# A change to a kernel

A Trainium2 kernel in raw Bass. Each change is traced through the code before it is run; then its result is given, and at the end why.

## The inputs

From the reference program:

~~~python
D_MODEL = 1024
BATCH = 1
SEQ = 512
DEPTH = 1
CHUNK = 64
GROUP_W = 512
N_GROUPS = 3
D_MIX = N_GROUPS * GROUP_W
H_A = 4
DH_A = GROUP_W // H_A
CONV_K = 4
POOL_WINDOWS = (2, 4, 8, 16)
N_POOL = len(POOL_WINDOWS)
DC_B = GROUP_W // N_POOL
H_C = 4
DH_C = GROUP_W // H_C
N_MEM = 256
EPS = 1e-6
_SIZES = (2 * GROUP_W, GROUP_W, GROUP_W, GROUP_W, 2 * H_A, GROUP_W, GROUP_W, GROUP_W, GROUP_W)
N_IN = sum(_SIZES)
_OFFS = tuple(int(v) for v in np.cumsum(_SIZES)[:-1])
SG_CHUNK = 128
SG_WIDTH = D_MODEL
SG_GROUPS = 8
SG_GROUP_DIM = SG_WIDTH // SG_GROUPS
GLA_HEADS = 4
GLA_KEY_DIM = D_MODEL // 2
GLA_VAL_DIM = D_MODEL
GLA_HEAD_K = GLA_KEY_DIM // GLA_HEADS
GLA_HEAD_V = GLA_VAL_DIM // GLA_HEADS
GLA_GATE_RANK = 16
GLA_GATE_TEMP = 16.0
GLA_CHUNK = 64
D_FF = 4 * D_MODEL
LN_EPS = 1e-5
DEEPNORM_ALPHA = (2.0 * DEPTH) ** 0.25
DEEPNORM_BETA = (8.0 * DEPTH) ** -0.25
D_IN = sum(SPLITS)
SPLIT_POINTS = [int(s) for s in np.cumsum(SPLITS)[:-1]]
def setup_inputs(seed=0):
    out = dict(first_inputs(seed))
    for name, value in second_inputs(seed + 1).items():
        if name != "x":
            out[name + "_2"] = value
    return out
def setup_inputs(seed=0):
    import zlib
    import numpy as np
    out = dict(_drawn_inputs(seed))
    spreads = {}
    factors = {'conv_b': 8.0,
     'mem_norm_g': 8.0,
     'b_in_2': 6.169,
     'sg_ln_g_2': 53.465,
     'sg_ln_b_2': 200.0,
     'sg_b_s_2': 6.223,
     'gla_w_gate2_2': 3.219,
     'gla_b_gate_2': 7.963,
     'gla_norm_g_2': 6.806,
     'ln1_b_2': 2.818,
     'ln2_b_2': 2.738,
     'pool_scale': 2.736,
     'mlstm_norm_g': 2.744}
    for name, (base, spread) in spreads.items():
        noise = np.random.default_rng([zlib.crc32(name.encode()), seed]).standard_normal(out[name].shape)
        drawn = base * np.exp(spread * noise) if base else spread * noise
        out[name] = __import__('jax').numpy.asarray(drawn.astype(out[name].dtype))
    for name, factor in factors.items():
        out[name] = (out[name] * factor).astype(out[name].dtype)
    return out
~~~

## The kernel

This version passes the check below. Parts that the changes do not touch are left out, as marked.

~~~python
import numpy as np
P = 128
S = 512
D = 1024
TT = S // P
KC = D // P
NMEM = 256
MT = NMEM // P
H = 4
GW = 512
RMS_EPS = 1e-6
LN_EPS = 1e-5
SCALE = float(P) ** -0.5
ALPHA = 2.0 ** 0.25
TEMP = 16
# ... lines 16 to 20 left out
K1 = 1024
# ... lines 22 to 37 left out
PAIRS = 8
P1, P5, P6, P2, P7, P3, P4 = range(7)
FF1_PRODUCTS = 7 * (PAIRS - 1)
# ... lines 41 to 77 left out
def two_blocks(nc, a, out, x1_spill, m_spill, s_spill):
# ... lines 79 to 96 left out
    def at(name, shape, offset, dt=f32):
        return nc.alloc_sbuf_tensor_at(name, shape, dt, offset=offset)
# ... lines 99 to 103 left out
    RAW = [place(f"w_raw{i}", [P, 2048]) for i in range(2)]
    WH = [place(f"w_hi{i}", [P, 2048], f32r) for i in range(2)]
    WL = [place(f"w_lo{i}", [P, 2048], f32r) for i in range(2)]
    XS = top[0]
    top[0] += 32 * K1
    TURNED = top[0]
    TH = place("act_t_hi", [P, KC, S], f32r)
    TL = place("act_t_lo", [P, KC, S], f32r)
    A = top[0]
# ... lines 113 to 124 left out
    SSQ = place("mean_squares", [P, 16])
    RST = place("rstd", [P, 16])
# ... lines 127 to 239 left out
    STATE = at("gla_state", [P, H, 256], A + 80 * K1)
    OJ = at("gla_o", [P, D], A + 84 * K1)
    L1G = at("ln1_g_all", [P, D], A + 72 * K1)
    F1 = at("ff_hidden", [P, 8, 2048], A + 16 * K1)
# ... lines 244 to 257 stand in the diff
    C1, C5, CU = [at(f"ff1_part{i}", [P, 512], XS + 2 * K1 * i) for i in range(3)]
    UPH = [at(f"w_ff1_hi{i}", [P, 4, 256], o, f32r) for i, o in
           enumerate((base + 16 * K1, base + 20 * K1, base + 24 * K1, base + 28 * K1, A + 80 * K1))]
    UPL = [at(f"w_ff1_lo{i}", [P, 4, 256], o, f32r) for i, o in
# ... lines 262 to 265 left out
    MH = [WH[0], at("w_hi3", [P, 2048], XS, f32r), WH[1]]
    ML_ = [WL[0], at("w_lo3", [P, 2048], XS + 8 * K1, f32r), WL[1]]
    MRAW = [at("w_raw2", [P, 2048], TURNED), RAW[0], RAW[1], at("w_raw3", [P, 2048], TURNED + 8 * K1)]
# ... lines 269 to 276 left out
    C_NORM, C_MEMN, C_CW, C_CB, C_MN, C_PS = 0, 8, 16, 48, 56, 60
# ... lines 278 to 282 left out
    with ctx:
# ... lines 284 to 287 left out
        w_hi, w_lo, w_used = sem("w_hi_done"), sem("w_lo_done"), sem("w_block_used")
# ... lines 289 to 291 left out
        own_lo = sem("w_lo_of_first_ff1_block")
# ... lines 293 to 296 left out
        w2_loaded, w2_hi, w2_lo = sem("w_ff1_block1_loaded"), sem("w_ff1_block1_hi"), sem("w_ff1_block1_lo")
        up_sum, up_hi, up_lo = sem("w_ff1_sums"), sem("w_ff1_hi"), sem("w_ff1_lo")
        h1_hi, h1_lo, left_sum, left_hi_done, left_lo_done = (sem(s) for s in ("h1_t_hi", "h1_t_lo", "h1_sums", "h1_sums_hi", "h1_sums_lo"))
        ff1_product, part_copied, parts_added, last_relu = (sem("ff1_" + s) for s in
# ... lines 301 to 304 left out
        bank_free = [sem(f"bank_free{b}") for b in range(8)]
# ... lines 306 to 341 left out
        turn, uses, block_done = {}, [0] * 8, {}
# ... lines 343 to 346 left out
        def free(ins, key):
            ins.then_inc(bank_free[turn[key][0]], 1)
        def drained(eng, key):
            b, u = turn[key]
            eng.wait_ge(bank_free[b], u + 1)
# ... lines 352 to 360 left out
        def tile_of(j):
            return slice(j * P, j * P + P)
        ff1_0 = first["ff1"]
        HI_0, LO_0 = len(blocks), len(blocks) - 1
# ... lines 365 to 458 left out
        wo2_done = {}
# ... lines 460 to 465 left out
        def wo2_left_of(i):
            if i in (P5, P6):
                return OSUM[:, :, :]
            return m_quadrant(*{P1: (0, 0), P2: (0, 1), P3: (0, 1), P7: (0, 0), P4: (1, 1)}[i])
        def vo_key(i, t):
            return ("vo", i // 7, VO_FIRST.get(i % 7, i % 7), t)
        up = a["w_ff1_2"][0].rearrange("(k c p) (q n f) -> q k n p c f", p=P, k=2, n=2, f=256)
        QUAD_IN = {P1: (0, 0), P2: (1, 0), P3: (1, 1)}
        SUM_OF = {P5: 1, P6: 2, P7: 3, P4: 4}
        def up_raw_tile(k, n):
            return RAW[n][:, 1024 * k:1024 * (k + 1)].rearrange("p (c f) -> p c f", c=4)
        def up_place(i):
            return up_raw_tile(*{P1: (0, 0), P5: (0, 1), P6: (0, 1), P2: (1, 0), P7: (0, 0), P3: (1, 1), P4: (1, 0)}[i])
# ... lines 479 to 488 stand in the diff
        def ff1_quadrant(q, m, n):
            return F1[:, q, :].rearrange("p (n t m c) -> p n t m c", n=2, t=2, m=2)[:, n, :, m, :]
        def two(t):
            return t.rearrange("p (t c) -> p t c", t=2)
# ... lines 493 to 500 left out
        def _(pe):
            n_used = [0]
            def take(b, key):
                turn[key] = (b, uses[b])
                if uses[b]:
                    pe.wait_ge(bank_free[b], uses[b])
# ... lines 507 to 514 left out
            def fm_block(n, xh, xl, between=None, chunk_ready=None):
                wh, wlo = weights(n, (WH, WL))
                pe.wait_ge(w_lo, n + 1)
# ... lines 518 to 563 left out
            def fm_block_by_halves(n, name, done, turns):
                wh, wlo = weights(n, (WH, WL))
                pe.wait_ge(w_lo, n + 1)
# ... lines 567 to 588 left out
            def tm_block(n, g, groups, lhs, tiles=TT, between=None):
                wh, wlo = weights(n, (WH, WL))
                by_halves = blocks[n][1] == "vm"
                if not by_halves:
                    pe.wait_ge(w_lo, n + 1)
                for j in range(tiles):
# ... lines 595 to 597 left out
                    for kk in range(4):
                        if by_halves and j == 0 and kk == 0: pe.wait_ge(w0_lo, n + 2)
                        if by_halves and j == 0 and kk == 2: pe.wait_ge(w_lo, n + 1)
# ... lines 601 to 853 left out
            def w_out_products():
                block_w = {n: (WH[slot_of(n)], WL[slot_of(n)]) for n in range(WO, WO + 4)}
                sum_w = {i: (WH[s], WL[s]) for i, s in WO_SLOT.items()}
                pe.wait_ge(w_lo, WO + 1)
                wo_product(0, block_w[WO], 2, begin=True, part=True)
                wo_done[M1] = (vo_first, 8)
                pe.wait_ge(w_lo, WO + 2)
                wo_done[M2] = wo_product(1, block_w[WO + 1], 2, onto=(vo_copied, 7))
                pe.wait_ge(w_lo, WO + 3)
# ... lines 863 to 872 left out
                pe.wait_ge(w_lo, WO + 4)
# ... lines 874 to 881 left out
            def wo2_product(i, between=None):
                wh, wl = (four_chunks(t) for t in wo2_right(i))
                lh, ll = wo2_left(i)
                pe.wait_ge(vo_lo, WO2_SPLITS + WO2_RIGHT.index(i) + 1)
                pe.wait_ge(x_lo, E_WO2 + WO2_LEFT.index(i) + 1)
# ... lines 887 to 931 left out
            for n in range(ff1_0):
# ... lines 933 to 952 left out
                elif n == GATES:
                    fm_block(n, TH, TL, lambda: thin(0, "thin_gates"), lambda k: drained(pe, ("xT", k)))
# ... lines 955 to 963 left out
            slot_before.update({WO + 2: block_done[WO - 1], Q: wo_done[M7], Q + 1: block_done[Q], GATES + 2: vo_done[M2], GATES + 3: vo_done[M3], GATES + 4: vo_done[M7], GATES + 5: vo_done[M4],
                                Q + 2: vo_done[V2_], Q + 3: vo_done[V3], Q + 4: vo_done[V7], Q + 5: vo_done[V4]})
            for i, before in {M1: block_done[GATES - 1], M2: block_done[GATES], M5: block_done[GATES + 1], M3: vo_done[M5],
                              M6: block_done[GATES + 2], M7: vo_done[M6], M4: block_done[GATES + 3],
                              V1: wo_done[M4], V2_: vo_done[V1], V5: block_done[Q + 1], V3: vo_done[V5],
                              V6: block_done[Q + 2], V7: vo_done[V6], V4: block_done[Q + 3]}.items():
                slot_before["vo", i] = before
            def ff1_pair_by_halves(turns):
                pair = weights(ff1_0, (WH, WL)), tuple(t[:, :].rearrange("p (k c) -> p k c", k=KC) for t in (W2H, W2L))
# ... lines 973 to 988 stand in the diff
                                    turn_row("h1T", h1_done, turns[b, t, k])
                            if half:
# ... lines 991 to 997 stand in the diff
                dst = ff1_bank(q, i)
# ... lines 999 to 1007 stand in the diff
                    pe.wait_ge(bank_free[b], uses[b])
                if q > 2:
                    if i == P1: pe.wait_ge(last_relu, q - 2)
                    if i == P5: pe.wait_ge(parts_added, 3 * (q - 2))
                if i == P6: pe.wait_ge(part_copied, 3 * (q - 1) + 1)
                if i == P7: pe.wait_ge(part_copied, 3 * (q - 1) + 3)
                if i == P3: pe.wait_ge(part_copied, 3 * (q - 1) + 2)
                if i == P4: pe.wait_ge(parts_added, 3 * (q - 1) + 2)
                new = i in (P1, P5, P2)
# ... lines 1017 to 1020 left out
                last.then_inc(ff1_product, 1)
# ... lines 1022 to 1041 left out
            def product_ready(p):
                pe.wait_ge(w_lo, LO_0 + p + 1)
# ... lines 1044 to 1060 left out
        def _(act):
# ... lines 1062 to 1066 left out
            def split(n, loads=0, more=0):
                w = blocks[n][2].shape[1] * blocks[n][2].shape[2]
                act.wait_ge(*((vm0_loaded, 16) if n == first["vm"] else (w_loaded[n % 2], loads + 16 * (n // 2 + 1 - (n % 2 == 0 and n > 2)))))
                if n >= 2 and slot_of(n) != 2:
                    s, v = slot_before.get(n, block_done.get(n - 2))
                    act.wait_ge(s, more + v)
                c0 = w // 2 if n in (1, 2, 3, GATES) else 0
                if c0 and n != 1:
                    act.activation(WH[n % 2][:, 0:c0], raw_of(n)[:, 0:c0], ACT.Copy).then_inc(w_half_hi, 1)
                act.activation(WH[slot_of(n)][:, c0:w], raw_of(n)[:, c0:w], ACT.Copy).then_inc(w_hi, 1)
# ... lines 1077 to 1101 left out
            def vo_first_copies():
                act.wait_ge(vo_first, 2)
                for t in range(2):
                    b = bank[VO_BANK[M1] + t]
                    act.activation(V[:, 2 + t, :, 0:P], quarters(b[:, :]), ACT.Copy).then_inc(vo_copied, 1)
                    act.activation(O[:, t, :], b[:, :], ACT.Copy, scale=-1.0).then_inc(vo_copied, 1)
                    act.activation(O[:, 2 + t, :], b[:, :], ACT.Copy, scale=-1.0).then_inc(vo_copied, 1)
# ... lines 1109 to 1134 left out
            def mean_squares(dst, src, c, before=0):
                if before:
                    act.wait_ge(squared, before)
                act.activation(dst, src, ACT.Square, scale=1 / 32, accum_out=SSQ[:, c:c + 1]).then_inc(squared, 1)
# ... lines 1139 to 1143 left out
            def mem_values_scaled():
                for j in range(MT):
                    drained(act, ("tm", first["vm"], j))
                    act.wait_ge(rstd_done, TT + j + 1)
                    act.activation(VM[:, j, :], VM[:, j, :], ACT.Copy, scale=RST[:, j:j + 1]).then_inc(vm_scaled, 1)
# ... lines 1149 to 1198 left out
            def squares_o(j):
                if j:
                    full(act, ("oT", j - 1, 1))
                for h in range(H):
                    b = full(act, ("o2", j, h // 2))
                    act.activation(OJ[:, h * DV:h * DV + DV], b[:, (h % 2) * DV:(h % 2 + 1) * DV], ACT.Square,
                                   scale=1 / 16, accum_out=SSQ[:, 10 + h:11 + h]).then_inc(squared, 1)
# ... lines 1206 to 1213 left out
            def side(n):
# ... lines 1215 to 1268 left out
                if n == GO - 3:
                    act.wait_ge(lv_qk, LAST_LEVEL + 6)
                    act.activation(ETOT[:, :], CUM[:, :].rearrange("p (c t) -> p c t", t=P)[:, :, P - 1], ACT.Exp,
                                   scale=1 / TEMP).then_inc(etot_done, 1)
                    act.activation(EE[:, :], CUM[:, :], ACT.Exp, scale=1 / TEMP).then_inc(qc_exp, 1)
                if n == GO - 2:
                    act.wait_ge(kd_arg, 1)
                    act.activation(EE[:, :], EE[:, :], ACT.Exp, scale=1 / TEMP).then_inc(kd_exp, 1)
# ... lines 1277 to 1288 left out
            def up_hi_of(g):
                q, i = 1 + g // 7, g % 7
                if i in QUAD_IN:
                    k, n = QUAD_IN[i]
                    act.wait_ge(up_raw[k][n], 16 * q)
                else:
                    act.wait_ge(up_sum, 4 * (q - 1) + SUM_OF[i])
                if g >= FF1_SLOTS:
                    act.wait_ge(ff1_product, g - FF1_SLOTS + 1)
                else:
                    act.wait_ge(*(block_done[ff1_0 + 1] if g == 4 else wo2_done[P4 if g < 2 else P7]))
                act.activation(UPH[g % FF1_SLOTS][:, :, :], up_place(i), ACT.Copy).then_inc(up_hi, 1)
            def drain(n):
# ... lines 1302 to 1311 left out
                if name in ("q", "k"):
                    c0 = 4 if name == "k" else 0
                    for key, c in fm:
                        b = full(act, key)
                        act.activation(QK[:, c0 + c, :], b[:, :], ACT.Identity, bias=col(C_CB + c0 + c),
                                       scale=col(C_CW + 24 + c0 + c)).then_inc(conv_first, 1)
# ... lines 1318 to 1358 left out
            def wo2_right_hi(i):
# ... lines 1360 to 1362 left out
                else:
                    act.wait_ge(quad_sum[WO2_QUEUE[r]], 16 * {P5: 1, P6: 2, P4: 3, P7: 1}[i])
# ... lines 1365 to 1370 left out
                if i == P2: act.wait_ge(*block_done[ff1_0 - 2])
                if i == P6: act.wait_ge(*block_done[ff1_0 - 1])
                if i == P7: act.wait_ge(*wo2_done[P1])
                if i == P4: act.wait_ge(*wo2_done[P2])
                act.activation(wo2_right(i)[0][:, :], ORAW[r][:, :], ACT.Copy).then_inc(vo_hi, 1)
            def wo2_left_hi_of(i):
                if i == P1: act.wait_ge(m_ready, 4)
                if i == P2:
                    act.wait_ge(m_ready, KC)
                    act.wait_ge(*block_done[ff1_0 - 1])
                if i in (P5, P6, P3, P7): act.wait_ge(vo_sum, WO2_SUMS + (P5, P6, P3, P7).index(i) + 1)
                if i == P3: act.wait_ge(*wo2_done[P1])
                if i == P4: act.wait_ge(vo_lo, WO2_SPLITS + WO2_RIGHT.index(P7) + 1)
                act.activation(wo2_left(i)[0][:, :, :], wo2_left_of(i), ACT.Copy).then_inc(x_hi, 1)
            def w_out2_operands():
# ... lines 1386 to 1409 stand in the diff
                act.activation(RES[:, j, :], RES[:, j, :], ACT.Identity, bias=NMR[:, j:j + 1],
                               scale=RST[:, j:j + 1]).then_inc(h1_done, 1)
            def h1_rows_hi(j):
                b = full(act, ("h1T", j, 0))
                for c in range(4):
                    ins = act.activation(H1T[:, c, tile_of(j)], b[:, tile_of(c)], ACT.Identity, bias=col(C_L1B + c), scale=col(C_L1G + c))
                free(ins, ("h1T", j, 0))
                for half in range(2):
                    drained(act, ("h1T", j, half))
                    c = slice(4 * half, 4 * half + 4)
                    act.activation(TH[:, c, tile_of(j)], H1T[:, c, tile_of(j)], ACT.Copy).then_inc(h1_hi, 1)
# ... lines 1421 to 1424 left out
            def wo_split(i, before):
# ... lines 1426 to 1428 left out
                act.activation(WH[WO_SLOT[i]][:, :], raw[:, :], ACT.Copy).then_inc(vo_hi, 1)
# ... lines 1430 to 1475 left out
            def mem_chunks_hi(c0, c1, s):
                act.wait_ge(memt_in[s], 16)
                for c in range(c0, c1):
                    act.activation(MEMH[:, c, :], MEMT[:, c, :], ACT.Copy, scale=col(C_MEMN + c)).then_inc(t_hi, 1)
            act.wait_ge(w0_loaded[0], 16)
            act.activation(WH[0][:, 0:512], RAW[0][:, 0:512], ACT.Copy).then_inc(w0_hi, 1)
# ... lines 1482 to 1484 left out
            act.activation(WH[0][:, 512:1024], RAW[0][:, 512:1024], ACT.Copy).then_inc(w_hi, 1)
            mem_chunks_hi(2, 4, 1)
            act.wait_ge(w1_loaded, 16)
            act.activation(WH[1][:, 0:1024], RAW[1][:, 0:1024], ACT.Copy).then_inc(w_half_hi, 1)
            act.wait_ge(w_loaded[0], 16)
            act.activation(WH[0][:, 1024:], RAW[0][:, 1024:], ACT.Copy).then_inc(w0_hi, 1)
# ... lines 1491 to 1514 left out
            def left_sum_hi(dst, src, need):
                act.wait_ge(left_sum, need)
                act.activation(dst, src, ACT.Copy).then_inc(left_hi_done, 1)
# ... lines 1518 to 1523 left out
            def right_hi(p):
                i, s = divmod(p, QUADS)
                if i in (M1, M3, M2):
                    act.wait_ge(quad_raw[s], 16 * (VO_LOADS[s] + 1 + (M1, M3, M2).index(i)))
                else:
                    act.wait_ge(quad_sum[s], 16 * (VO_ADDS[s] + 1 + (M5, M6, M4, M7).index(i)))
                if p == 0: act.wait_ge(ff1_product, FF1_PRODUCTS - 2)
                if p == 1: act.wait_ge(parts_added, 3 * (PAIRS - 1))
                if p == 2: act.wait_ge(ff1_product, FF1_PRODUCTS)
                if p >= 3: slot_left(p)
                act.activation(MH[split_slot(p)][:, :], MRAW[s][:, :], ACT.Copy).then_inc(w_hi, 1)
            def left_hi(p):
                i, s = divmod(p, QUADS)
                if i == M1: act.wait_ge(f1_done, 8 * s + 4)
                if i == M5: act.wait_ge(hidden_diff, s + 1)
                if i == M6: act.wait_ge(hidden_sums, s + 1)
                if i == M3: act.wait_ge(hidden_sums, QUADS + s + 1)
                if i == M7: act.wait_ge(hidden_sums, 2 * QUADS + s + 1)
                if p == 0: act.wait_ge(ff1_product, FF1_PRODUCTS - 5)
                if p == 1: act.wait_ge(ff1_product, FF1_PRODUCTS - 4)
                if p == 2: act.wait_ge(ff1_product, FF1_PRODUCTS)
                if p >= 3: slot_left(p)
                act.activation(MXH[split_slot(p)], left_of(i, s), ACT.Copy).then_inc(x_hi, 1)
            def part_copy(q, i):
                act.wait_ge(ff1_product, 7 * (q - 1) + i + 1)
                if q > 1 and i == P1: act.wait_ge(parts_added, 3 * (q - 1))
                act.activation({P1: C1, P5: C5, P6: CU}[i][:, :], ff1_bank(q, i)[:, :], ACT.Copy).then_inc(part_copied, 1)
            def relu_last(q):
                act.wait_ge(ff1_product, 7 * q)
                act.activation(ff1_quadrant(q, 1, 0), two(ff1_bank(q, P4)[:, :]), ACT.Relu).then_inc(last_relu, 1)
# ... lines 1554 to 1559 left out
                f = ff1_quadrant(q, *((0, 0), (1, 1), (0, 1))[r])
                act.activation(f, f, ACT.Square).then_inc(f1_done, 1)
            def square_last(q):
                act.wait_ge(last_relu, q)
# ... lines 1564 to 1579 stand in the diff
                if i == P4: relu_last(q)
                if g + FF1_SLOTS < FF1_PRODUCTS: up_hi_of(g + FF1_SLOTS)
                if i == P7: relu_sum(q, 0)
                if i == P3:
                    square_sum(q, 0)
                    relu_sum(q, 1)
                if i == P4:
                    square_sum(q, 1)
                if q > 1 and i == P1:
# ... lines 1589 to 1610 left out
        def _(dve):
# ... lines 1612 to 1616 left out
            def lower(dst, src, hi):
                return dve.tensor_tensor(dst, src, hi.bitcast(f32), ALU.subtract)
            def split(n, more=0):
                w = blocks[n][2].shape[1] * blocks[n][2].shape[2]
                c0 = w // 2 if n in (1, 2, 3, GATES) else 0
                if c0 and n != 1:
                    dve.wait_ge(w_half_hi, n)
                    ins = lower(WL[n % 2][:, 0:c0], raw_of(n)[:, 0:c0], WH[n % 2][:, 0:c0])
                    ins.then_inc(w0_lo, 1)
                dve.wait_ge(w_hi, more + (n + 1))
                lower(WL[slot_of(n)][:, c0:w], raw_of(n)[:, c0:w], WH[slot_of(n)][:, c0:w]).then_inc(w_lo, 1)
            def vo_split(i):
# ... lines 1629 to 1631 left out
                if c0:
                    dve.wait_ge(vo_hi, vo_count(i) - 1)
                    lower(lo[:, 0:c0], raw[:, 0:c0], hi[:, 0:c0]).then_inc(vo_lo, 1)
                dve.wait_ge(vo_hi, vo_count(i))
                lower(lo[:, c0:], raw[:, c0:], hi[:, c0:]).then_inc(vo_lo, 1)
# ... lines 1637 to 1657 left out
            def x_t_raw(u, m):
# ... lines 1659 to 1667 left out
                dve.tensor_tensor(XR[u][m][:, :, :], TH[:, :, c].bitcast(f32), TL[:, :, c].bitcast(f32), ALU.add).then_inc(xr_done, 1)
            def vo_left_lo_of(i):
                dve.wait_ge(vo_left_hi, vo_left_count(i))
                hi, lo = vo_left_slot(i)
                lower(lo[:, :, :], vo_sum_of(i), hi[:, :, :]).then_inc(vo_left_lo, 1)
            def vo_fold(i):
                u, m = divmod(i, 7)
                for t in range(2):
# ... lines 1676 to 1680 left out
                    if m in VO_FIRST:
# ... lines 1682 to 1685 left out
                        if t: dve.wait_ge(vo_added, 10 * u + 2 * list(VO_FIRST).index(m))
# ... lines 1687 to 2084 left out
            def x_chunks_lo(n):
                for c in TURN_X[n]:
                    dve.wait_ge(t_hi, KC + c + 1)
                    free(dve.scalar_tensor_tensor(TL[:, c, :], bank[4 + c % 4][:, :], col(C_NORM + c),
                                                  TH[:, c, :].bitcast(f32), ALU.mult, ALU.subtract), ("xT", c))
            def side(n):
# ... lines 2091 to 2094 left out
                if n in (2, first["u"]):
# ... lines 2096 to 2098 left out
                    lower(w, THIN_RAW[:, :, :].unsqueeze(2).to_broadcast(w.shape), THIN_W[i][:, :, :, 0:THIN]).then_inc(thin_lo, 1)
# ... lines 2100 to 2105 left out
                if n == LOW:
                    r = slice(4 * THIN, 6 * THIN)
                    dve.wait_ge(gate2_hi, 1)
                    lower(WG2S[r, :], WG2[r, :], WG2S[r, :]).then_inc(gate2_lo, 1)
# ... lines 2110 to 2187 left out
                if n == ff1_0 - 1: add_branches(4, 6)
            def rows_lo(name, j, t0):
                for i in range(2):
                    dve.wait_ge(t_hi, t0 + 2 * j + i + 1)
                    free(lower(TL[:, 4 * i:4 * i + 4, tile_of(j)], quarters(bank[2 + i][:, :]),
                               TH[:, 4 * i:4 * i + 4, tile_of(j)]), (name, j, i))
            def h1_right_chunks(j):
                b = full(dve, ("h1T", j, 1))
                for c in range(4):
# ... lines 2197 to 2208 stand in the diff
                if half == (1 if j < 2 else 0):
                    link(ins)
                    mean_var(j).then_inc(ln_var, 1)
            def h1_times_g(j):
                if j == 0: dve.wait_ge(ln_in, 16)
                full(dve, ("h1T", j, 1))
                dve.tensor_tensor(RES[:, j, :], RES[:, j, :], L1G[:, :], ALU.mult).then_inc(h1_done, 1)
            def up_sums(g):
                q, i = 1 + g // 7, g % 7
                b11, b12, b21, b22 = (up_raw_tile(k, n) for k in range(2) for n in range(2))
                if i == P5:
# ... lines 2220 to 2229 left out
                if i == P4:
                    dve.wait_ge(up_lo, 7 * (q - 1) + P2 + 1)
                    dve.tensor_tensor(b21, b21, b12, ALU.subtract).then_inc(up_sum, 1)
            def up_lo_of(g):
                dve.wait_ge(up_hi, g + 1)
                lower(UPL[g % FF1_SLOTS][:, :, :], up_place(g % 7), UPH[g % FF1_SLOTS][:, :, :]).then_inc(up_lo, 1)
# ... lines 2236 to 2277 left out
            def wo2_right_lo(i):
                dve.wait_ge(vo_hi, WO2_SPLITS + WO2_RIGHT.index(i) + 1)
                lower(wo2_right(i)[1][:, :], ORAW[WO2_RAW[i]][:, :], wo2_right(i)[0][:, :]).then_inc(vo_lo, 1)
            def wo2_left_lo_of(i):
                dve.wait_ge(x_hi, E_WO2 + WO2_LEFT.index(i) + 1)
                lower(wo2_left(i)[1][:, :, :], wo2_left_of(i), wo2_left(i)[0][:, :, :]).then_inc(x_lo, 1)
            def wo2_m_sum(i):
                if i == P5:
                    dve.wait_ge(m_ready, KC)
                    dve.wait_ge(*block_done[ff1_0 - 1])
                    ins = dve.tensor_tensor(OSUM[:, :, :], m_quadrant(1, 0), m_quadrant(1, 1), ALU.subtract)
                if i == P6: ins = dve.tensor_tensor(OSUM[:, :, :], OSUM[:, :, :], m_quadrant(0, 0), ALU.subtract)
                if i == P3:
                    dve.wait_ge(vo_sum, WO2_SUMS + 2)
                    ins = dve.tensor_tensor(m_quadrant(0, 1), m_quadrant(0, 1), OSUM[:, :, :], ALU.add)
                if i == P7: ins = dve.tensor_tensor(m_quadrant(0, 0), m_quadrant(0, 0), m_quadrant(1, 0), ALU.subtract)
                ins.then_inc(vo_sum, 1)
            def wo2_rows(m, n, t):
                return RES[:, 2 * m + t, 512 * n:512 * n + 512]
            def wo2_part_fold(i, t):
                r = wo2_rows(*{P1: (0, 0), P5: (1, 1), P6: (0, 1), P7: (1, 1)}[i], t)
                dve.wait_ge(vo_first, WO2_PARTS + WO2_PART[i] + t + 1)
                b = bank[(4 if i == P5 else 2) + t]
                if i == P7:
                    dve.wait_ge(vo_added, WO2_ADDS + WO2_PART[P5] + t + 1)
                    ins = dve.tensor_tensor(r, r, b[:, :], ALU.subtract)
                else:
                    ins = dve.scalar_tensor_tensor(r, r, ALPHA, b[:, :], ALU.mult, ALU.subtract if i == P6 else ALU.add)
                ins.then_inc(vo_added, 1)
            def wo2_last_fold(i, t):
                key = ("wo2", {P2: 6, P3: 4, P4: 2}[i], t)
                r = wo2_rows(*{P2: (0, 0), P3: (0, 1), P4: (1, 0)}[i], t)
                b = full(dve, key)
                if i != P4:
                    dve.wait_ge(vo_added, WO2_ADDS + WO2_PART[P1 if i == P2 else P6] + t + 1)
                    ins = dve.tensor_tensor(r, r, b[:, :], ALU.add)
                else:
                    ins = dve.scalar_tensor_tensor(r, r, ALPHA, b[:, :], ALU.mult, ALU.add)
                free(ins, key)
                drained(dve, key)
            def w_out2_operands():
# ... lines 2319 to 2363 stand in the diff
            def wo_split(i):
                dve.wait_ge(vo_hi, wo_count(i))
                lower(WL[WO_SLOT[i]][:, :], wo_raw_of(i)[0][:, :], WH[WO_SLOT[i]][:, :]).then_inc(vo_lo, 1)
            def x1_rows(m, n, t):
# ... lines 2368 to 2456 left out
            lower(WL[0][:, 0:512], RAW[0][:, 0:512], WH[0][:, 0:512]).then_inc(w0_lo, 1)
            mem_chunks_lo(0, 2)
            dve.wait_ge(w_hi, 1)
            lower(WL[0][:, 512:1024], RAW[0][:, 512:1024], WH[0][:, 512:1024]).then_inc(w_lo, 1)
            mem_chunks_lo(2, 4)
            dve.wait_ge(w_half_hi, 1)
            lower(WL[1][:, 0:1024], RAW[1][:, 0:1024], WH[1][:, 0:1024]).then_inc(w0_lo, 1)
            dve.wait_ge(w0_hi, 2)
            lower(WL[0][:, 1024:], RAW[0][:, 1024:], WH[0][:, 1024:]).then_inc(w0_lo, 1)
# ... lines 2466 to 2485 left out
            def squares(m):
                for t in range(2):
                    drained(dve, ("fm", ff1_0 + m, t))
# ... lines 2489 to 2491 left out
            def left_sums():
                a11, a12, a21, a22 = (turned(H1T, m, k) for m in range(2) for k in range(2))
                for half in range(2):
                    drained(dve, ("h1T", TT - 1, half))
                dve.wait_ge(h1_lo, 2 * TT)
# ... lines 2497 to 2503 left out
            def left_sum_lo(dst, src, hi, n):
                dve.wait_ge(left_hi_done, n)
                lower(dst, src, hi).then_inc(left_lo_done, 1)
            def add_part(q, i):
                m, n, part = {P2: (0, 0, C1), P7: (1, 1, C5), P3: (0, 1, CU)}[i]
                dve.wait_ge(ff1_product, 7 * (q - 1) + i + 1)
                dve.wait_ge(part_copied, 3 * (q - 1) + {P2: 1, P7: 2, P3: 3}[i])
# ... lines 2511 to 2515 left out
            def sum_two(s):
                dve.wait_ge(ff1_product, FF1_PRODUCTS - 1)
# ... lines 2518 to 2524 left out
            def right_lo(p):
                dve.wait_ge(w_hi, HI_0 + p + 1)
                lower(ML_[split_slot(p)][:, :], MRAW[p % QUADS][:, :], MH[split_slot(p)][:, :]).then_inc(w_lo, 1)
            def left_lo(p):
                dve.wait_ge(x_hi, E_FF2 + p + 1)
                lower(MXL[split_slot(p)], left_of(*divmod(p, QUADS)), MXH[split_slot(p)]).then_inc(x_lo, 1)
# ... lines 2531 to 2550 left out
            def last_norm(j, parts=1):
# ... lines 2552 to 2558 left out
                link(dve.reciprocal(RST[:, j:j + 1], RST[:, j:j + 1]))
                for i in range(parts):
                    h = slice(i * D // parts, (i + 1) * D // parts)
                    dve.scalar_tensor_tensor(RES[:, j, h], RES[:, j, h], RST[:, j:j + 1], L2B[:, h], ALU.mult,
                                             ALU.add).then_inc(h2_done, 1)
# ... lines 2564 to 2578 stand in the diff
                if i in (P2, P7, P3): add_part(q, i)
                if i == P7 and g + FF1_SLOTS < FF1_PRODUCTS: up_sums(g + FF1_SLOTS)
                if g + FF1_SLOTS < FF1_PRODUCTS: up_lo_of(g + FF1_SLOTS)
                if i not in (P2, P1) and g + FF1_SLOTS + 1 < FF1_PRODUCTS: up_sums(g + FF1_SLOTS + 1)
                if i == P4 and g + 7 < FF1_PRODUCTS: up_sums(g + 7)
                if i == P4 and q % 2 == 0:
                    difference(q // 2 - 1)
                if i == P1 and 2 <= q < 2 + TT: h1_times_g(q - 2)
# ... lines 2587 to 2626 left out
        def _(pool):
# ... lines 2628 to 2646 left out
            def add_weights(i, k, n):
                u, s = i // 7, int(i % 7 == M3)
                pool.wait_ge(vo_lo, vo_count(i))
                pool.dma_start(four_chunks(VOR[2 * u + s]), vo_w[u][k, n], accum_op=ALU.add).then_inc(quad_sum[s], 16)
# ... lines 2651 to 2664 left out
            def add_w_out(s, k, n):
                pool.dma_start(four_chunks(YOR[s]), wo_w[k][n], accum_op=ALU.add).then_inc(quad_sum[s], 16)
# ... lines 2667 to 2712 left out
            def add_w_out2(r, k, n, after):
                pool.wait_ge(vo_lo, WO2_SPLITS + WO2_RIGHT.index(after) + 1)
                pool.dma_start(four_chunks(ORAW[r]), wo2_w[k, n], accum_op=ALU.add).then_inc(quad_sum[WO2_QUEUE[r]], 16)
            add_w_out2(0, 0, 1, P1)
            add_w_out2(1, 0, 1, P3)
            add_w_out2(0, 1, 1, P5)
            pool.wait_ge(m_ready, KC)
# ... lines 2720 to 2726 stand in the diff
                pool.tensor_scalar(NMR[:, j:j + 1], MV[:, j, 0:1], RST[:, j:j + 1], -1.0, ALU.mult, ALU.mult).then_inc(centered, 1)
            for j in range(TT):
                pool.wait_ge(h1_done, TT + j + 1)
                pool.dma_start(RES[:, j, :], a["ln1_b_2"][0].partition_broadcast(P), accum_op=ALU.add).then_inc(ln_in, 16)
            def add_block(i, s, k, n):
                pool.wait_ge(w_lo, LO_0 + QUADS * i + s + 1)
                pool.dma_start(four_chunks(MRAW[s]), down[s, k, n], accum_op=ALU.add).then_inc(quad_sum[s], 16)
# ... lines 2734 to 2744 left out
        def _(sp):
            def load(n, src, more=0):
                if n >= 2:
                    sp.wait_ge(w_lo, more + (n - 1))
                k, c = blocks[n][2].shape[1:]
                sp.dma_start(RAW[n % 2][:, 0:k * c].rearrange("p (k c) -> p k c", c=c), src).then_inc(w_loaded[n % 2], 16)
            def load_part(n, k0, k1, s):
                c = slice(k0, k1)
                sp.dma_start(RAW[n][:, :].rearrange("p (k c) -> p k c", k=KC)[:, c, :], blocks[n][2][:, c, :]).then_inc(s, 16)
# ... lines 2754 to 2810 left out
            sp.dma_start(four_chunks(ORAW[0]), wo2_w[0, 0]).then_inc(quad_raw[WO2_QUEUE[0]], 16)
            sp.dma_start(four_chunks(ORAW[1]), wo2_w[1, 1]).then_inc(quad_raw[WO2_QUEUE[1]], 16)
            sp.wait_ge(w_lo, ff1_0 - 1)
            sp.dma_start(four_chunks(ORAW[2]), wo2_w[1, 0]).then_inc(quad_raw[WO2_QUEUE[2]], 16)
# ... lines 2815 to 2832 stand in the diff
                    sp.wait_ge(up_sum, 4 * (q - 1))
                    load_up(q, 0, 1)
                    sp.wait_ge(up_lo, 7 * (q - 2) + P3 + 1)
                    load_up(q, 1, 1)
                    sp.wait_ge(up_lo, 7 * (q - 2) + P4 + 1)
                    load_up(q, 1, 0)
            def load_quad(s, k, n):
                sp.dma_start(four_chunks(MRAW[s]), down[s, k, n]).then_inc(quad_raw[s], 16)
            for s in range(QUADS):
                if s == 0: sp.wait_ge(ff1_product, FF1_PRODUCTS - 5)
                if s == 1: sp.wait_ge(up_lo, FF1_PRODUCTS)
                if s == 3: sp.wait_ge(ff1_product, FF1_PRODUCTS)
                load_quad(s, 0, 0)
            for s in range(QUADS):
                sp.wait_ge(w_lo, LO_0 + QUADS * M4 + s + 1)
                load_quad(s, 1, 1)
            for s in range(QUADS):
                sp.wait_ge(w_lo, LO_0 + QUADS * M7 + s + 1)
# ... lines 2851 to 2864 left out
        half = P >> (l + 1)
# ... lines 2866 to 2898 left out
~~~

## The check

Each version is built for the chip and then run in the instruction-level simulator with its race detector on. The run must end, and the outputs must be finite and agree with the reference within bounds. A version can fail by a data race, a semaphore race, a deadlock, NaN or inf, wrong values, a read of memory that it has not written, or a refusal by the build. The simulator fills memory that was never written with NaN and refuses most reads of bytes that still belong to an earlier tile.

## Change 1, to the kernel above

~~~diff
--- before.py
+++ after.py
@@ -244,14 +244,15 @@
     ORAW = [at(f"w_out2_sums{i}", [P, 2048], A + (16 + 8 * i) * K1) for i in range(2)] + [RAW[0]]
     OH = [WH[2], at("w_out2_hi1", [P, 2048], A + 32 * K1, f32r), at("w_out2_hi2", [P, 2048], XS + 8 * K1, f32r), WH[0], WH[1]]
     OL = [WL[2], at("w_out2_lo1", [P, 2048], A + 80 * K1, f32r), at("w_out2_lo2", [P, 2048], XS + 16 * K1, f32r), WL[0], WL[1]]
-    WH.append(OH[2])
-    WL.append(OL[2])
+    WH.append(OH[1])
+    WL.append(OL[1])
+    WL4 = at("w_ff1_block0_lo", [P, 2048], A + 80 * K1)
     OLEFT = (XS, TURNED, TURNED + 8 * K1, TURNED + 16 * K1, XS + 24 * K1, A + 24 * K1)
     OLH, OLL = ([at(f"m_left{i}_{s}", [P, 4, 256], o + d, f32r) for i, o in enumerate(OLEFT)] for s, d in (("hi", 0), ("lo", 4 * K1)))
     OSUM = at("m_sum", [P, 4, 256], TURNED + 24 * K1)
-    W2 = at("w_ff1_block1", [P, 2048], A + 32 * K1)
-    W2H = at("w_ff1_block1_hi", [P, 2048], A + 80 * K1, f32r)
-    W2L = at("w_ff1_block1_lo", [P, 2048], A + 32 * K1, f32r)
+    W2H = at("w_ff1_block1_hi", [P, 2048], XS + 8 * K1, f32r)
+    W2L = at("w_ff1_block1_lo", [P, 2048], XS + 16 * K1, f32r)
+    W2L4 = at("w_ff1_block1_minus_hi", [P, 2048], XS + 16 * K1)
     H1T = at("h1_t", [P, KC, S], A + 56 * K1)
     SAH = [at(f"h1_sum{i}_hi", [P, 4, 256], XS + 8 * K1 * (i - 1), f32r) for i in (2, 3, 4)]
     SAL = [at(f"h1_sum{i}_lo", [P, 4, 256], XS + 8 * K1 * (i - 1) + 4 * K1, f32r) for i in (2, 3, 4)]
@@ -479,10 +480,10 @@
         def turned(t, m, k):
             return t[:, 4 * k:4 * k + 4, 256 * m:256 * m + 256]
         def ff1_left(i):
-            if i in (P6, P7, P3):
-                j = {P6: 0, P7: 1, P3: 2}[i]
+            if i in (P6, P7, P5):
+                j = {P6: 0, P7: 1, P5: 2}[i]
                 return SAH[j], SAL[j]
-            m, k = {P1: (0, 0), P2: (0, 1), P5: (1, 0), P4: (1, 1)}[i]
+            m, k = {P1: (0, 0), P2: (0, 1), P3: (1, 0), P4: (1, 1)}[i]
             return turned(TH, m, k), turned(TL, m, k)
         def ff1_bank(q, i):
             return bank[(2 if q % 2 == 0 else 5) + {P2: 1, P5: 2, P3: 2}.get(i, 0)]
@@ -973,16 +974,15 @@
                 for half in range(2):
                     c = slice(half * S // 2, (half + 1) * S // 2)
                     for b, (wh, wlo) in enumerate(pair):
-                        if half == 0 and b == 0: pe.wait_ge(own_lo, 1)
-                        if half == 0 and b == 1: pe.wait_ge(w2_lo, 1)
+                        if half == 0 and b == 0: pe.wait_ge(own_lo, 16)
+                        if half == 0 and b == 1: pe.wait_ge(w2_lo, 16)
                         for t in range(2):
                             key = ("fm", ff1_0 + b, t)
                             if half == 0:
                                 take(2 * b + t, key)
                             for k in range(KC):
                                 if b == 0 and t == 0 and k % 4 == 0:
-                                    for j in (2 * half, 2 * half + 1):
-                                        pe.wait_ge(h1_lo, 2 * j + k // 4 + 1)
+                                    pe.wait_ge(h1_lo, (2, 4, 7, 8)[2 * half + k // 4])
                                 last = three(bank[2 * b + t][:, c], wh[:, k, tile_of(t)], wlo[:, k, tile_of(t)], TH[:, k, c], TL[:, k, c],
                                              k == 0, k == KC - 1)
                                 if half == 0 and (b, t, k) in turns:
@@ -991,7 +991,7 @@
                                 give(last, key)
                         b0, u = turn[key]
                         block_done[ff1_0 + b] = (bank_full[b0], u + 1)
-            ff1_pair_by_halves({(0, 1, 2): 2, (1, 0, 4): 3})
+            ff1_pair_by_halves({(1, 0, 0): 2, (1, 1, 0): 3})
             def ff1_multiply(q, i):
                 g = 7 * (q - 1) + i
                 lh, ll = ff1_left(i)
@@ -999,9 +999,8 @@
                 pe.wait_ge(up_lo, g + 1)
                 if q == 1:
                     if i == P1: pe.wait_ge(bank_free[5], uses[5])
-                    if i == P5:
-                        pe.wait_ge(bank_free[7], uses[7])
-                        pe.wait_ge(left_lo_done, 4)
+                    if i == P5: pe.wait_ge(bank_free[7], uses[7])
+                    if i in (P5, P6, P7, P3): pe.wait_ge(left_lo_done, (P5, P6, P7, P3).index(i) + 1)
                     if i == P2: pe.wait_ge(bank_free[6], uses[6])
                 if q == 2 and i in (P1, P5, P2):
                     b = {P1: 2, P5: 4, P2: 3}[i]
@@ -1386,24 +1385,29 @@
                 wo2_left_hi_of(P2)
                 wo2_left_hi_of(P5)
                 wo2_right_hi(P6)
+                wo2_left_hi_of(P6)
                 wo2_right_hi(P7)
-                wo2_left_hi_of(P6)
                 wo2_left_hi_of(P3)
+                wo2_left_hi_of(P7)
                 wo2_right_hi(P4)
-                wo2_left_hi_of(P7)
+                act.wait_ge(*wo2_done[P5])
+                split(ff1_0)
                 wo2_left_hi_of(P4)
+                act.wait_ge(w_hi, ff1_0 + 1)
+                act.activation(WL4[:, :], WH[4][:, :].bitcast(f32), ACT.Copy, scale=-1.0).then_inc(w2_hi, 1)
+                act.wait_ge(w2_loaded, 16)
                 act.wait_ge(*wo2_done[P3])
-                split(ff1_0)
+                act.activation(W2H[:, :], RAW[1][:, :], ACT.Copy).then_inc(w2_hi, 1)
+                act.wait_ge(w2_hi, 2)
+                act.activation(W2L4[:, :], W2H[:, :].bitcast(f32), ACT.Copy, scale=-1.0).then_inc(w2_hi, 1)
                 h1_normed(0)
                 h1_normed(1)
                 h1_rows_hi(0)
                 h1_rows_hi(1)
-                act.wait_ge(w2_loaded, 16)
-                act.activation(W2H[:, :], W2[:, :], ACT.Copy).then_inc(w2_hi, 1)
+                up_hi_of(0)
                 h1_normed(2)
+                h1_normed(3)
                 h1_rows_hi(2)
-                h1_normed(3)
-                up_hi_of(0)
                 h1_rows_hi(3)
             def h1_normed(j):
                 act.wait_ge(centered, j + 1)
@@ -1564,16 +1568,15 @@
                 f = ff1_quadrant(q, 1, 0)
                 act.activation(f, f, ACT.Square).then_inc(f1_done, 1)
             up_hi_of(1)
-            act.wait_ge(*block_done[ff1_0])
-            left_sum_hi(SAH[0][:, :, :], turned(H1T, 0, 0), 3)
+            left_sum_hi(SAH[2][:, :, :], turned(H1T, 1, 1), 1)
             up_hi_of(2)
-            left_sum_hi(SAH[1][:, :, :], turned(H1T, 1, 0), 3)
-            left_sum_hi(SAH[2][:, :, :], turned(H1T, 0, 1), 4)
             up_hi_of(3)
             relus(0)
             act.wait_ge(*block_done[ff1_0 + 1])
-            left_sum_hi(turned(TH, 1, 0), turned(H1T, 1, 1), 4)
+            left_sum_hi(SAH[0][:, :, :], turned(H1T, 0, 0), 3)
+            left_sum_hi(SAH[1][:, :, :], turned(H1T, 1, 0), 3)
             up_hi_of(4)
+            left_sum_hi(turned(TH, 1, 0), turned(H1T, 0, 1), 4)
             for g in range(FF1_PRODUCTS):
                 q, i = 1 + g // 7, g % 7
                 if i in (P1, P5, P6): part_copy(q, i)
@@ -2197,12 +2200,11 @@
                     ins = dve.tensor_scalar(H1T[:, 4 + c, tile_of(j)], b[:, tile_of(c)], col(C_L1G + 4 + c), col(C_L1B + 4 + c),
                                             ALU.mult, ALU.add)
                 free(ins, ("h1T", j, 1))
-            def h1_rows_lo(j):
-                for half in range(2):
-                    c = slice(4 * half, 4 * half + 4)
-                    drained(dve, ("h1T", j, half))
-                    dve.wait_ge(h1_hi, 2 * j + half + 1)
-                    lower(TL[:, c, tile_of(j)], H1T[:, c, tile_of(j)], TH[:, c, tile_of(j)]).then_inc(h1_lo, 1)
+            def h1_rows_lo(j, half):
+                c = slice(4 * half, 4 * half + 4)
+                drained(dve, ("h1T", j, half))
+                dve.wait_ge(h1_hi, 2 * j + half + 1)
+                lower(TL[:, c, tile_of(j)], H1T[:, c, tile_of(j)], TH[:, c, tile_of(j)]).then_inc(h1_lo, 1)
             def row_stats(j, half):
                 if j >= 2 and half == 1: dve.wait_ge(vo_added, WO2_ADDS + WO2_PART[P7] + j - 1)
                 ins = half_stats(RES, j, half)
@@ -2319,45 +2321,46 @@
                 wo2_m_sum(P5)
                 wo2_left_lo_of(P2)
                 wo2_left_lo_of(P5)
+                wo2_m_sum(P6)
                 wo2_right_lo(P6)
-                wo2_m_sum(P6)
                 wo2_left_lo_of(P6)
                 wo2_right_lo(P7)
                 dve.wait_ge(x1_back, 16)
                 for t in range(2): wo2_part_fold(P1, t)
                 wo2_m_sum(P3)
+                wo2_m_sum(P7)
                 wo2_part_fold(P5, 0)
                 wo2_left_lo_of(P3)
                 wo2_part_fold(P5, 1)
-                wo2_m_sum(P7)
+                wo2_left_lo_of(P7)
                 for t in range(2): wo2_last_fold(P2, t)
+                row_stats(0, 0)
+                wo2_part_fold(P6, 0)
                 wo2_right_lo(P4)
-                wo2_left_lo_of(P7)
-                for t in range(2): wo2_part_fold(P6, t)
-                for t in range(2): row_stats(t, 0)
+                wo2_part_fold(P6, 1)
+                wo2_last_fold(P3, 0)
+                row_stats(0, 1)
+                wo2_last_fold(P3, 1)
+                row_stats(1, 0)
+                row_stats(1, 1)
                 wo2_left_lo_of(P4)
+                for t in range(2): wo2_part_fold(P7, t)
+                h1_right_chunks(0)
+                row_stats(2, 1)
+                h1_rows_lo(0, 0)
+                row_stats(3, 1)
+                h1_right_chunks(1)
+                h1_rows_lo(1, 0)
+                h1_rows_lo(0, 1)
+                h1_rows_lo(1, 1)
                 for t in range(2):
-                    wo2_last_fold(P3, t)
-                    row_stats(t, 1)
-                for t in range(2): wo2_part_fold(P7, t)
-                dve.wait_ge(w_hi, ff1_0 + 1)
-                lower(WL[4][:, :], RAW[0][:, :], WH[4][:, :]).then_inc(own_lo, 1)
-                h1_right_chunks(0)
-                for t in range(2): row_stats(2 + t, 1)
-                wo2_last_fold(P4, 0)
-                row_stats(2, 0)
-                h1_right_chunks(1)
-                h1_rows_lo(0)
-                h1_rows_lo(1)
-                wo2_last_fold(P4, 1)
-                row_stats(3, 0)
-                dve.wait_ge(w2_hi, 1)
-                lower(W2L[:, :], W2[:, :], W2H[:, :]).then_inc(w2_lo, 1)
+                    wo2_last_fold(P4, t)
+                    row_stats(2 + t, 0)
                 h1_right_chunks(2)
-                h1_rows_lo(2)
+                up_lo_of(0)
+                for half in range(2): h1_rows_lo(2, half)
                 h1_right_chunks(3)
-                up_lo_of(0)
-                h1_rows_lo(3)
+                for half in range(2): h1_rows_lo(3, half)
             def wo_left_lo(x):
                 dve.wait_ge(x_hi, x + 1)
                 lower(wo_left(x)[1][:, :, :], wo_left_of(x), wo_left(x)[0][:, :, :]).then_inc(x_lo, 1)
@@ -2564,15 +2567,15 @@
             up_sums(1)
             left_sums()
             up_lo_of(1)
+            left_sum_lo(SAL[2][:, :, :], turned(H1T, 1, 1), SAH[2][:, :, :], 1)
             up_sums(2)
-            left_sum_lo(SAL[0][:, :, :], turned(H1T, 0, 0), SAH[0][:, :, :], 1)
             up_lo_of(2)
-            left_sum_lo(SAL[1][:, :, :], turned(H1T, 1, 0), SAH[1][:, :, :], 2)
-            left_sum_lo(SAL[2][:, :, :], turned(H1T, 0, 1), SAH[2][:, :, :], 3)
             up_lo_of(3)
             up_sums(4)
-            left_sum_lo(turned(TL, 1, 0), turned(H1T, 1, 1), turned(TH, 1, 0), 4)
+            left_sum_lo(SAL[0][:, :, :], turned(H1T, 0, 0), SAH[0][:, :, :], 2)
+            left_sum_lo(SAL[1][:, :, :], turned(H1T, 1, 0), SAH[1][:, :, :], 3)
             up_lo_of(4)
+            left_sum_lo(turned(TL, 1, 0), turned(H1T, 0, 1), turned(TH, 1, 0), 4)
             up_sums(6)
             for g in range(FF1_PRODUCTS):
                 q, i = 1 + g // 7, g % 7
@@ -2720,7 +2723,13 @@
             pool.dma_start(RES[:, :, :], x1_spill.rearrange("(j p) n -> p j n", p=P)).then_inc(x1_back, 16)
             load_all(L1G[:, :], a["ln1_g_2"][0], ln_in)
             add_w_out2(0, 1, 0, P6)
+            ff1_w = a["w_ff1_2"][0].rearrange("(k p) (b n) -> b p k n", p=P, n=256)
+            pool.wait_ge(w2_hi, 1)
+            pool.dma_start(WL4[:, :].rearrange("p (k c) -> p k c", k=KC), ff1_w[0], accum_op=ALU.add).then_inc(own_lo, 16)
             for j in range(TT):
+                if j == 1:
+                    pool.wait_ge(w2_hi, 3)
+                    pool.dma_start(W2L4[:, :].rearrange("p (k c) -> p k c", k=KC), ff1_w[1], accum_op=ALU.add).then_inc(w2_lo, 16)
                 pool.wait_ge(ln_var, TT + j + 1)
                 rstd(RST[:, j:j + 1], MV[:, j, 1:2], 1, 1.0, LN_EPS)
                 pool.wait_ge(rstd_done, roots[0])
@@ -2815,18 +2824,18 @@
             sp.wait_ge(vo_lo, WO2_SPLITS + WO2_RIGHT.index(P2) + 1)
             load(ff1_0, blocks[ff1_0][2])
             sp.wait_ge(*wo2_done[P5])
-            sp.dma_start(W2[:, :].rearrange("p (k c) -> p k c", k=KC),
+            sp.dma_start(RAW[1][:, :].rearrange("p (k c) -> p k c", k=KC),
                          a["w_ff1_2"][0].rearrange("(k p) n -> p k n", p=P)[:, :, 256:512]).then_inc(w2_loaded, 16)
             def load_up(q, k, n):
                 sp.dma_start(up_raw_tile(k, n), up[q, k, n]).then_inc(up_raw[k][n], 16)
             for q in range(1, PAIRS):
                 if q == 1:
-                    sp.wait_ge(w_lo, LO_0)
+                    sp.wait_ge(w_hi, ff1_0 + 1)
+                    load_up(q, 0, 0)
+                    load_up(q, 1, 0)
+                    sp.wait_ge(w2_hi, 2)
                     load_up(q, 0, 1)
                     load_up(q, 1, 1)
-                    sp.wait_ge(own_lo, 1)
-                    load_up(q, 0, 0)
-                    load_up(q, 1, 0)
                 else:
                     sp.wait_ge(up_lo, 7 * (q - 2) + P7 + 1)
                     load_up(q, 0, 0)
~~~

### Trace

1. Hunks in order.
 - Buffers: slot 4 of `WH`/`WL` becomes `OH[1]`/`OL[1]` (A+32K, A+80K), with `WL4` as an f32 alias of A+80K. `W2H`, `W2L` and `W2L4` go to XS+8K and XS+16K. `W2` is gone.
 - `ff1_left`: P5 takes `SAH[2]`, P3 takes TH/TL (1,0).
 - PE pair: waits on `own_lo`, `w2_lo` become 16, `h1_lo` counts become (2,4,7,8), and the turns move.
 - `ff1_multiply`: graded `left_lo_done` waits.
 - ACT: split moved earlier, negated copies added, h1 order changed, left sums reordered.
 - DVE: `h1_rows_lo(j, half)`, folds and stats reordered, two `lower` calls removed, left sums reordered.
 - Pool: two accumulating DMAs. SP: second block goes into RAW[1], and the first `load_up` calls get new waits.

2. Is slot 4 free at the new split? A+32K holds `OH[1]`. The old code loaded `W2` there after `wo2_done[P5]`, and the new split follows `act.wait_ge(*wo2_done[P5])`. A+80K is `OL[1]`, the lo half of the same right operand. `WL4` is written after that wait too, and also after `act.wait_ge(w_hi, ff1_0 + 1)`, so the read of `WH[4]` is ordered.

3. Is XS+8K..24K free for block 1? It is `OH[2]`/`OL[2]`. The old split wrote it after `wo2_done[P3]`, and the same wait stands before the `W2H` copy. `W2L4` is written next, behind `w2_hi` 2.

4. Do the residuals come out right? `WL4 = -hi`, then the Pool DMA adds `ff1_w[0]`, columns 0..255, giving w − hi. `W2L4` gets `ff1_w[1]`, columns 256..511, which matches the RAW[1] source `[:, :, 256:512]`. Views are [128, 8, 256] on both sides. Accumulation is issued from GpSimd, the only legal side per the Trainium skill's DMA page. That page also warns about other accesses to the same bytes during an accumulate. The copy is ordered before by `w2_hi` 1 and 3, and PE reads only after `own_lo` 16 and `w2_lo` 16, the full counts. The matmul reads through f32r names bytes written as f32; w − hi has few significant bits, so precision is not lost. The skill does not state a build rule on this, which leaves a small risk.

5. `w2_hi` increments are `WL4` 1, `W2H` 2, `W2L4` 3, all from ACT in program order. Pool waits 1 and 3, SP waits 2. Each value has one meaning.

6. RAW[1] reload: its previous reader is `lower` of block ff1_0−1. SP waits `wo2_done[P5]`; PE reached P5 after multiplying that block, which had waited for its `w_lo`. That closes it. `load_up(1,·,0)` overwrites RAW[0], whose only reader is now the ACT split, covered by `w_hi` ff1_0+1. `load_up(1,·,1)` overwrites RAW[1], read by the `W2H` copy, covered by `w2_hi` 2. The removed `lower` calls leave no DVE reader.

7. wo2 operand order. ACT lefts remain P6, P3, P7, P4 and rights P6, P7, P4, so the `x_hi` and `vo_hi` counts keep their meaning. DVE keeps the same orders, and `vo_sum` still goes P5, P6, P3, P7. `OSUM` is overwritten by `wo2_m_sum(P6)` only after `wo2_left_lo_of(P5)`, which waited for ACT's copy. The earlier `wo2_m_sum(P7)` overwrites m(0,0), already consumed by P1's split and P6's sum. ACT's P7 left no longer follows P4's wait on `wo2_done[P2]`. The wait for P1 through P3's left still precedes it; the slot map is left out.

8. Folds and stats. `row_stats(0,0)` follows the P2 folds, each with `drained`. `row_stats(0,1)` follows P3 fold 0, (1,1) follows P3 fold 1, and (2,1),(3,1) wait on P7's `vo_added`. `row_stats(2,0)` and (3,0) follow P4's folds. `ln_var` arises in order 0,1,2,3. P3's fold now precedes `wo2_left_lo_of(P4)`; this would hang only if PE ran P4 before P3. P4 is last in the printed left and right sequences, so P4 last is indicated, though the PE list is not printed.

9. Could Pool hang? At j=0 it needs `w2_hi` 1, at j=1 `w2_hi` 3. ACT reaches 3 after `w2_loaded` and `wo2_done[P3]`, both before `h1_normed(0)`, so neither depends on `centered`. `up_hi_of(0)` waits `wo2_done[P4]`; P4's ACT left is already issued and DVE's lo precedes `h1_right_chunks(0)`. No cycle.

10. `h1_lo` sequence: (0,0),(1,0),(0,1),(1,1),(2,0),(2,1),(3,0),(3,1). PE half 0, k 0..3 needs rows 0,1 half 0, which is 2; k 4..7 needs 4. Half 1, k 0..3 needs (2,0) and (3,0), count 7; k 4..7 needs 8. The table is exact. ACT's `h1_hi` order is still by j, and `2 * j + half + 1` fits.

11. The moved turns: row 2 after (1,0,0), row 3 after (1,1,0), both in half 0 and before half 1 needs them. Would the transposes take bank 2 or 3, now accumulating? `turn_row`'s banks are left out. Row 3 formerly turned at (1,0,4) with bank 2 open, and `ff1_multiply` waits for banks 5, 7 and 6 at q=1, which points to h1T on 4..7. ACT runs `h1_normed(3)` before `h1_rows_hi(2)`; `row_stats(3,0)` precedes `h1_right_chunks(2)` on DVE, so it is supplied.

12. Left sums: H1T (1,1) goes to `SAH[2]` for P5, (0,0) to `SAH[0]` for P6, (1,0) to `SAH[1]` for P7, (0,1) to TH(1,0) for P3. These are the same pairings as before with two places exchanged. Need 1 for (1,1): the in-place sum must precede any overwrite of a21, so first is consistent; the summing lines are unprinted. `SAH[2]`/`SAL[2]` fill XS+24K..32K, outside W2H/W2L. `SAH[0]`, `SAH[1]` and TH(1,0) are written after `block_done[ff1_0 + 1]`. `left_lo_done` 1..4 is SAL[2], SAL[0], SAL[1], TL, matching (P5, P6, P7, P3).

13. `UPH[4]` at A+80K overwrites `WL4` only after `block_done[ff1_0 + 1]`. F1 slice 2 at A+32K is written only by later groups.

14. Weighing: no printed line shows a fault. The riskiest new access is the accumulating DMA into `WL4`/`W2L4` read by PE, closed by `pe.wait_ge(own_lo, 16)` and `pe.wait_ge(w2_lo, 16)`. Residual doubt lies in PE's unprinted wo2 order, the `turn_row` banks and the f32/f32r aliasing. The forecast is a pass.

Verdict before the run: it passes the check (chance of passing: 80 in 100).

### Result

The version read memory that it had not written, or went out of bounds.

~~~text
RuntimeError: Attempt to read data for sbuf tensor w_out2_lo1_211 (id: 168) accessed memory that's potentially conflicting with
  - w_ff1_block0_lo_213 (line 98, 
~~~

## Trying a fix

The message, cut after "(line 98,", refuses a read through `w_out2_lo1`, because its bytes conflict with `w_ff1_block0_lo`. `WL.append(OL[1])` makes the first name slot 4's low half; `WL4` is a second tensor at A + 80 * K1. ACT writes `-hi` into `WL4` and Pool adds the weights there, but PE takes the pair from `WL`. Nothing writes `OL[1]` after `WL4`, although the bytes are finished. The added alias and accumulation set this off. `W2L` has the same slip: only `W2L4` is written. A repair must write each residual through the f32r tensor that PE reads. ACT copies after the full DMA counts do so; the passing kernel already read `W2` and wrote `W2L` over the same bytes. Bitcasting PE's read would leave its operand without an f32r writer.

~~~diff
--- before.py
+++ after.py
@@ -975,6 +975,6 @@
                     c = slice(half * S // 2, (half + 1) * S // 2)
                     for b, (wh, wlo) in enumerate(pair):
-                        if half == 0 and b == 0: pe.wait_ge(own_lo, 16)
-                        if half == 0 and b == 1: pe.wait_ge(w2_lo, 16)
+                        if half == 0 and b == 0: pe.wait_ge(w2_hi, 4)
+                        if half == 0 and b == 1: pe.wait_ge(w2_hi, 5)
                         for t in range(2):
                             key = ("fm", ff1_0 + b, t)
@@ -1405,4 +1405,8 @@
                 h1_rows_hi(0)
                 h1_rows_hi(1)
+                act.wait_ge(own_lo, 16)
+                act.activation(WL[4][:, :], WL4[:, :], ACT.Copy).then_inc(w2_hi, 1)
+                act.wait_ge(w2_lo, 16)
+                act.activation(W2L[:, :], W2L4[:, :], ACT.Copy).then_inc(w2_hi, 1)
                 up_hi_of(0)
                 h1_normed(2)
~~~

Both low halves are now last written under the names that PE reads. `w2_hi` 4 and 5 follow the complete DMAs, while Pool's waits for 1 and 3 and SP's for 2 keep their meaning. ACT's wait for `w2_lo` comes after `h1_normed(1)`, whose `centered` count follows Pool's second DMA issue, so no cycle appears. The risks are the unprinted place where PE turns rows 0 and 1, and another fault behind the refused read. A pass is likely. Chance of passing: 77 in 100.

The patched version failed with a data race.

~~~text
RaceCondition: Single-core race (core 0)
READ(act_t_hi_55) without proper synchronization with prior op WRITE(w_raw2_255) that updates w_quadrants0_loaded to 80, but this READ only waited on w_quadrants0_loaded >= 64. The prior op is SDMA packets on HWDGE queue of SP (qSPDynamicHW) engines 0,1,2,3,4,5,6,7,8,9,10,11,12,13,14,15 (#111 on engine 0).
Prior Instruction I-10396 :  SP DMACopy wait:S[ff1_product_done]>=44 out=[dt.float32@w_raw2_255_set:[[2048, 128], [512, 4], [1, 512]]] in=[dt.float32@in_w_ff2_2_set:[[1024, 128], [131072, 4], [1, 512]]] queue=qSPDynamicHW mode=Copy oob_is_err=True cce_op=AluOpType.bypass single_packet=False ant_dge_precooked=True  update:S[w_quadrants0_loaded]+=16
[cut]
~~~

### A second try, on top of the first

The refused read of `w_out2_lo1` is gone; the first cause held, and a fault behind it now shows. SP's load into `w_raw2`, `MRAW[0]`, waits for `ff1_product` 44, or `FF1_PRODUCTS - 5`, and races with a read of `act_t_hi`. `MRAW[0]` starts at `TURNED` and spans 8 KiB, chunks 0 to 3 of `TH`. Before the change, P5 was their last reader, and its seventh product is number 44. `ff1_left` now gives `turned(TH, 1, 0)` and `turned(TL, 1, 0)` to P3, whose last product is number 48. The load must wait for `FF1_PRODUCTS - 1`. The same count 44 in `left_hi` likely guards `MXH[0]` over the matching half of `TL`; that placement is unprinted. Moving both waits keeps P5's early operand. The message is cut.

~~~diff
--- before.py
+++ after.py
@@ -1548,5 +1548,5 @@
                 if i == M3: act.wait_ge(hidden_sums, QUADS + s + 1)
                 if i == M7: act.wait_ge(hidden_sums, 2 * QUADS + s + 1)
-                if p == 0: act.wait_ge(ff1_product, FF1_PRODUCTS - 5)
+                if p == 0: act.wait_ge(ff1_product, FF1_PRODUCTS - 1)
                 if p == 1: act.wait_ge(ff1_product, FF1_PRODUCTS - 4)
                 if p == 2: act.wait_ge(ff1_product, FF1_PRODUCTS)
@@ -2853,5 +2853,5 @@
                 sp.dma_start(four_chunks(MRAW[s]), down[s, k, n]).then_inc(quad_raw[s], 16)
             for s in range(QUADS):
-                if s == 0: sp.wait_ge(ff1_product, FF1_PRODUCTS - 5)
+                if s == 0: sp.wait_ge(ff1_product, FF1_PRODUCTS - 1)
                 if s == 1: sp.wait_ge(up_lo, FF1_PRODUCTS)
                 if s == 3: sp.wait_ge(ff1_product, FF1_PRODUCTS)
~~~

Product 48 is the last read of the first four chunks of `TH` and `TL`, since P4 reads the other four. The load and the left copy therefore come after every reader. Product 48 needs ACT's part copies through P6 and all `up_lo` counts, but not the new weights. A deadlock arises if the unprinted call of `left_hi(0)` stands before `part_copy(7, P6)`, which seems unlikely. Another displaced operand is the remaining risk. Chance of passing: 76 in 100.

The patched version passed the check.

The run confirms that the ownership and race faults are gone; the patched version was not run on a chip. The SP wait is the exact count for P3, but SP's in-order queue also holds back the later quadrant loads. The try named one count wrongly: product 48 waits for `up_lo` 48, and only P4, the 49th product, needs all 49. Two ACT copies take the place of the removed DVE `lower` calls. The `left_hi` wait guessed at left-out lines, and no run tested it alone.

## Why change 1 failed

In the simulator, most reads must go through the tensor that last wrote the bytes; this comes from the check's own text. Before the change, each `lower` wrote through the f32r tensor that PE read. For this fault only the checker objects, since the chip has no tensor names.

The second rule concerns reuse: a DMA into a buffer must wait for its last compute reader. Count 44 supplied that while P5 was the last product to read that buffer. That race could give wrong values on a chip.

The trace in hindsight. Step 4 went wrong. It noted that "The matmul reads through f32r names bytes written as f32" and treated this as a question of precision and of a build rule. It assumed that one address serves two names, against the stated refusal of bytes belonging to an earlier tile. Step 14 kept the aliasing only as a residual doubt. Its statement that no printed line shows a fault was false: the two names of each low half, the seventh-pair reads and SP's wait for 44 are all printed.

Step 12 also closed too early, because it checked only the start of the pairs. The exchange moved the last read of `turned(TH, 1, 0)` and `turned(TL, 1, 0)` from P5 to the later P3 in every pair, the last one included, and the waits that release these buffers were never recounted. The second run showed this as a race, and the patched version passed once the release waits had moved.

To carry over. When a change adds a second tensor name over an existing buffer, check that each read uses the name of the last write, even where type width and waits agree. When two products exchange the buffers of their operands, recheck every wait that releases either buffer.
